# A change to a kernel

A Trainium2 kernel in raw Bass. Each change is traced through the code before it is run; then its result is given, and at the end why.

## The inputs

From the reference program:

~~~python
D_MODEL = 1024
BATCH = 1
SEQ = 512
DEPTH = 2
DEC_BATCH = 8
DEC_SEQ = 1
PAST_LEN = 2048
PAGE_SIZE = 128
N_A_LAYERS = DEPTH // 2
N_B_LAYERS = DEPTH - N_A_LAYERS
SSM_GROUP = 16
SSM_GROUPS = D_MODEL // SSM_GROUP
SSM_STATE = 64
DT_MIN = 0.001
DT_MAX = 0.1
N_HEADS = 16
QK_NOPE = 64
QK_ROPE = 32
V_HEAD = 64
Q_LORA = 512
KV_LORA = 256
ROPE_THETA = 10000.0
Q_BLOCK = 128
SM_SCALE = 1.0 / math.sqrt(QK_NOPE + QK_ROPE)
NEG_INF = -1e30
PEER_HEADS = 8
N_KEYS = 128
N_EXPERTS = N_KEYS * N_KEYS
PEER_D_KEY = 256
PEER_TOPK = 16
PEER_TOKEN_BLOCK = 128
EPS = 1e-6
kernel_name = "yoco_s5_mla_peer_adaln_step"
~~~

The reference program's inputs, by name, type and shape:

~~~text
x_prompt: float32 [1, 512, 1024]
x_sample: float32 [8, 1, 1024]
state_ssm_re: float32 [1, 8, 64, 64]
state_ssm_im: float32 [1, 8, 64, 64]
cache_kv_latent: float32 [160, 128, 256]
cache_k_rope: float32 [160, 128, 32]
page_table: int32 [8, 16]
c_prompt: float32 [1, 1024]
c_sample: float32 [8, 1024]
w_mod: float32 [2, 1024, 6144]
b_mod: float32 [2, 6144]
g_norm: float32 [2, 2, 1024]
ssm_a_re: float32 [1, 64, 64]
ssm_a_im: float32 [1, 64, 64]
ssm_log_dt: float32 [1, 64]
ssm_b_re: float32 [1, 64, 64, 16]
ssm_b_im: float32 [1, 64, 64, 16]
ssm_c_re: float32 [1, 64, 16, 64]
ssm_c_im: float32 [1, 64, 16, 64]
ssm_d: float32 [1, 1024]
ssm_w_glu: float32 [1, 1024, 2048]
w_mod_kv: float32 [1024, 2048]
b_mod_kv: float32 [2048]
g_kv_norm: float32 [1024]
w_dkv: float32 [1024, 256]
g_ckv: float32 [256]
w_kr: float32 [1024, 32]
w_ukv: float32 [256, 16, 128]
w_dq: float32 [1, 1024, 512]
g_cq: float32 [1, 512]
w_uq: float32 [1, 512, 1536]
w_o: float32 [1, 1024, 1024]
peer_w_q: float32 [2, 1024, 2048]
peer_keys: float32 [2, 8, 2, 128, 128]
peer_u: float32 [2, 16384, 1024]
peer_v: float32 [2, 16384, 1024]
w_mod_final: float32 [1024, 2048]
b_mod_final: float32 [2048]
g_final: float32 [1024]
~~~

## The kernel

This version passes the check below. Parts that the changes do not touch are left out, as marked.

~~~python
from contextlib import ExitStack
import numpy as np
import concourse.bass as bass
from concourse import mybir
F32 = mybir.dt.float32
I32 = mybir.dt.int32
U32 = mybir.dt.uint32
ALU = mybir.AluOpType
ACT = mybir.ActivationFunctionType
AX = mybir.AxisListType
P = 128
D = 1024
KD = D // P
SEQ = 512
NTILE = SEQ // P
NB = 8
NC9 = 1 + NB
EPS = 1e-6
G = 64
GP = 16
# ... lines 21 to 32 left out
NH = 16
NOPE = 64
ROPE = 32
QKD = NOPE + ROPE
VH = 64
QL = 512
KVL = 256
# ... lines 40 to 47 left out
def program(nc, a):
    with ExitStack() as ctx:
# ... lines 50 to 55 left out
        psum = ctx.enter_context(nc.psum_tensor("psum", [P, 8, 512], F32))
        def at(off, n, p0=0, p1=P):
            assert off + n <= ARENA, (off, n)
            return arena[p0:p1, off:off + n]
# ... lines 60 to 70 left out
        IDENT = o; o += P
# ... lines 72 to 76 left out
        STAT = o; o += 64
# ... lines 78 to 105 left out
        ident = at(IDENT, P)
# ... lines 107 to 145 left out
        stat = at(STAT, 64)
# ... lines 147 to 237 left out
        XT = o; o += 2 * D
# ... lines 239 to 242 left out
        PMOD = o; o += 6 * D
# ... lines 244 to 255 left out
        DOTS = LAMT
        IDXP = DOTS + 4 * P
        assert IDXP + 2 * P <= R32_END
        FMOD = o; o += 2 * D
        FG = o; o += D
        HSP = o; o += D
# ... lines 262 to 296 left out
        def sums_read(t):
            return sum(8 if k % 5 < 4 else 1 for k in range(t + 1))
# ... lines 299 to 328 left out
        s_yr = sem("peer_sum_read")
        s_xn = sem("peer_out_ready")
# ... lines 331 to 336 left out
            return PH if t % 5 < 4 else PH // 4
        def slots_of(t):
            return P if t % 5 < 4 else SGRP
        def slot_no(t, m):
            layer, b = divmod(t, 5)
            return layer * (NTILE * P + SGRP) + b * P + m
        ATTENTION_STEPS = [("asq", 0), ("amean", 1), ("aroot", 1), ("anorm", 2, 3), ("aturn", 4, 5),
                           ("acopy", 5, 6), ("adkv", 6, 7), ("adq", 8, 9, 10, 11), ("alsq", 9, 13),
# ... lines 345 to 362 stand in the diff
                extra[m0 + 7].append(("turn", t, 0))
                extra[m0 + 8].append(("turn", t, 1))
                extra[m0 + 9].append(("turned", t))
                if t % 5 == 4:
                    for k in range(KD):
                        extra[m0 + 11 + k].append(("squery", t, k))
                    for m, what in enumerate(("squeried", "sturn", "sturned", "sscore", "sscored")):
                        extra[m0 + 20 + 2 * m].append((what, t))
                    return
                for m in range(4):
                    for q in range(4):
                        extra[m0 + 11 + 5 * m + q].append(("query", t, m, q))
                    wait = 0 if t == t0 and m == 0 else 1
                    extra[m0 + 15 + wait + 5 * m].append(("queried", t, m))
                    extra[m0 + 15 + 3 * wait + 5 * m].append(("score", t, m))
                    extra[m0 + 15 + 5 * wait + 5 * m].append(("scored", t, m))
# ... lines 379 to 385 left out
            for b in range(5):
                t = t0 + b
                extra = [[] for _ in range(slots_of(t))]
                if b == 0:
                    for m, steps in enumerate(first[ahead:36]):
                        extra[m // 3 if layer else m // 5] += steps
                    for h in range(1, PH):
                        for part in range(6):
                            m = 6 * (h - 1) + part
                            m = 1 + m if layer or m < 6 else 7 + int(1.5 * (m - 6))
                            extra[m].append(("top", t0, h, part))
                        if h in (1, 3, 7):
                            h0 = {1: 1, 3: 2, 7: 4}[h]
                            extra[m].append(("shift", t0, h0, h + 1))
                            extra[m + 1].append(("exps", t0, h0, h + 1))
                            extra[m + 2].append(("gates", t0, h0, h + 1))
                    if layer == 0:
                        for u in range(4, len(UNITS)):
                            m = 4 * (u - 3) - 3
                            for piece in range(4):
                                extra[m + piece].append(("glu", u, piece))
                            extra[m + 4].append(("gate", u))
                            extra[m + 5].append(("gsum", u))
                        extra[100].append(("smods",))
                if t == 1:
                    for m in range(12):
                        extra[1 + int(1.3 * m)].append(("top", t, 6 + m // 6, m % 6))
                    extra[16].append(("shift", t, 6, 8))
                    extra[17].append(("exps", t, 6, 8))
# ... lines 415 to 422 stand in the diff
                if b < 4:
                    at_ = 58 if t == 0 else 40 if b == 0 else 10
                    prep(t + 1, extra, at_)
                    at_ += 22 if b < 3 else 30
                    gap = 1.25 if t == 0 else 1.3 if b == 0 else 1.5 if b == 3 else 1.75
                    heads = 6 if t == 0 else heads_of(t + 1)
                    for m in range(6 * heads):
                        extra[at_ + int(gap * m)].append(("top", t + 1, *divmod(m, 6)))
                    at_ += int(gap * 6 * heads)
                    extra[at_].append(("shift", t + 1, 0, heads))
                    extra[at_ + 1].append(("exps", t + 1, 0, heads))
                    extra[at_ + 2].append(("gates", t + 1, 0, heads))
                if layer == 0 and b >= 3:
                    for m in range(slots_of(t)):
                        extra[m] += beside[P * (b - 3) + m]
                for m in range(slots_of(t)):
                    plan += extra[m] + [("slot", t, m)]
            plan += [("out", t0 + 4, 0), ("added", t0 + 4)]
            if layer == 0:
                for steps in beside[P + SGRP:]:
# ... lines 443 to 455 left out
        KVC = KVL + ROPE
        o = FIXED_END
        WDKV = o; o += KD * KVC
        WDQ = o; o += KD * QL
        WUQ = o; o += (QL // P) * NH * QKD
        MMOD = o; o += 4 * D
        CSN = o; o += 5 * ROPE
        MASK = o; o += P
        SMASK = o; o += NB * NB
        SUB = o; o += 1 + NB
        GCKV = o; o += KVL
        GCQ = o; o += QL
# ... lines 468 to 471 left out
        QTM = o; o += NH * SEQ
# ... lines 473 to 478 left out
        CKVT = HTR
        KRT = CKVT + 2 * (SEQ + NB)
        o = KRT + SEQ + NB
        assert o <= PMOD
# ... lines 483 to 485 left out
        PP = o; o += 2 * SEQ
        PTT = o; o += 2 * SEQ
        OO = o; o += D
        OTT = o; o += D
        QTS = LAMT
        QLT = QTS + NH * NB
        SUMS = QLT + 2 * NB * 32
        assert SUMS + 32 <= R32_END
        CK0 = o; o += KVL * 16
        ROWK = KVL * 16
        ROWR = ROPE * 16
        CK = [CK0, QTM, QTM + ROWK + ROWR]
        AXB = FMOD
        MQ = AXB + D
        MCQ = MQ + NH * QKD
        assert MCQ + QL <= HSP
        KVR = [HSP + D + KVC, HSP + D]
        assert o <= KVR[0] and KVR[0] + KVC <= ARENA
        AMH = [PMOD, PMOD + D]
        AMHT = [PMOD + 3 * D, PMOD + 4 * D]
# ... lines 506 to 511 stand in the diff
        KRS = QTM + 2 * (ROWK + ROWR)
        PB = KRS + 2 * 512
        PTB = PB + 2 * 512
        ACC = PTB + 2 * 512
        assert ACC + NB * KVL <= WV
        KTS = KT
        assert KTS + 2 * 2 * PAST <= WO
        QRZ = PP
# ... lines 520 to 530 left out
        assert o <= PTT + 2 * SEQ
        wdkv = at(WDKV, KD * KVC).rearrange("p (k n) -> p k n", k=KD)
        wdq = at(WDQ, KD * QL).rearrange("p (k n) -> p k n", k=KD)
        wuq = at(WUQ, (QL // P) * NH * QKD).rearrange("p (k n) -> p k n", k=QL // P)
        kt_ = at(KT, NH * SEQ).rearrange("p (h t) -> p h t", h=NH)
        wo = at(WO, KD * D).rearrange("p (k n) -> p k n", k=KD)
        qtm = at(QTM, NH * SEQ).rearrange("p (h t) -> p h t", h=NH)
        qts = at(QTS, NH * NB).rearrange("p (h b) -> p h b", h=NH)
        qlt = at(QLT, 2 * NB * 32).rearrange("p (c b h) -> p c b h", c=2, b=NB)
        vv = at(VV, NTILE * NH * VH).rearrange("p (i n) -> p i n", i=NTILE)
        wkt = at(WKT, NH * KVL, 0, NOPE).rearrange("p (h c) -> p h c", h=NH)
        wk = at(WK, 2 * NH * NOPE).rearrange("p (c n) -> p c n", c=2)
        wv = at(WV, 2 * NH * VH).rearrange("p (c n) -> p c n", c=2)
        ckvt = at(CKVT, 2 * (SEQ + NB)).rearrange("p (c t) -> p c t", c=2)
        csn = at(CSN, 5 * ROPE).rearrange("p (i k m) -> p i k m", i=5, k=2)
        kts = [at(KTS + i * 2 * PAST, 2 * PAST).rearrange("p (c t) -> p c t", c=2) for i in range(2)]
        krs = [at(KRS + i * 512, 512) for i in range(2)]
        pb = [at(PB + i * 512, 512) for i in range(2)]
        ptb = [at(PTB + i * 512, 512) for i in range(2)]
        acc = at(ACC, NB * KVL).rearrange("p (b c) -> p b c", b=NB)
# ... lines 551 to 556 stand in the diff
        s_mm1 = sem("attention_mods_loaded")
        s_mmr = sem("attention_mods_ready")
        s_hin = sem("attention_inputs_ready")
        s_tx = sem("attention_inputs_transposed")
        s_txc = sem("attention_input_transposes_copied")
        s_pr = sem("latent_products")
        s_tl = sem("latents_transposed")
        s_tlc = sem("latent_transposes_copied")
        s_lsq = sem("latent_squares_ready")
        s_lmn = sem("latent_means_ready")
        s_lrt = sem("latent_roots_ready")
        s_kvr = sem("latents_ready")
        s_kvs = [sem(f"latents_stored{i}") for i in range(2)]
        s_qsp = sem("head_queries_spilled")
        s_q = sem("head_query_products")
        s_qc = sem("head_queries_copied")
        s_qr = sem("head_queries_rotated")
        s_tqh = sem("head_queries_transposed")
        s_tqhc = sem("head_transposes_copied")
# ... lines 576 to 617 left out
        def out_no(t):
            return t + 1 if t < 5 else 5 + 2 * (t - 5) + 1
        block = ctx.enter_context(nc.Block())
        @block.sync
        def _(sp):
# ... lines 623 to 690 left out
            sp.dma_start(at(PMOD, 2 * D), mod_dram[0:1, 3 * D:5 * D].partition_broadcast(P)).then_inc(s_pmod, 16)
# ... lines 692 to 708 left out
            def glu_beside_experts():
# ... lines 710 to 720 left out
                sp.dma_start(at(PMOD + 3 * D, 3 * D, 0, NB), mod_dram[1:NC9, 3 * D:6 * D]).then_inc(s_pmod, 16)
                sp.wait_ge(s_out, 32 + 48)
                sp.dma_start(at(HSP, D, 0, NB), a["g_norm"][1:2, :].partition_broadcast(NB)).then_inc(s_pmod, 16)
            def peer_loads(layer):
# ... lines 725 to 727 left out
                sp.dma_start(at(PMOD + 3 * D, 3 * D, 0, NB), mod_dram[1:NC9, c0:c0 + 3 * D]).then_inc(s_pmod, 16)
# ... lines 729 to 740 left out
            def peer_tiles(layer, x_in, xs_in, x_out, xs_out):
                stage = f"peer{layer}"
                def load(t):
                    b = t % 5
                    if t % 5 >= 2:
                        sp.wait_ge(s_xn, out_no(t - 2))
                    src = x_in[P * b:P * (b + 1)] if b < 4 else xs_in
                    sp.dma_start(at(XT + (t % 2) * D, D, 0, rows_of(t)), src).then_inc(s_rld[t % 2], 16)
                def store(t):
                    b = t % 5
                    sp.wait_ge(s_xn, out_no(t) + layer)
                    dst = x_out[P * b:P * (b + 1)] if b < 4 else xs_out
# ... lines 753 to 801 left out
            def mod_rows(rows, done):
                r = slice(0, 1) if rows == P else slice(1, NC9)
                for m, c0 in ((0, 12 * D), (2, 6 * D)):
                    src = mod_dram[r, c0:c0 + 2 * D]
                    sp.dma_start(at((MMOD if rows == P else SMOD) + m * D, 2 * D, 0, rows),
                                 src.partition_broadcast(P) if rows == P else src).then_inc(done, 16)
            def gains(rows):
                for m, src in enumerate((a["g_kv_norm"], a["g_norm"][2:3, :])):
                    sp.dma_start(at(AMHT[m] if rows == P else SGAIN + m * D, D, 0, rows),
                                 src.partition_broadcast(rows)).then_inc(s_mm1, 16)
            def rows_in(j):
                sp.wait_ge(s_rst[j % 2], row_no(STORES, "peer0", j))
                sp.dma_start(at(AXB, D), x2_dram[P * j:P * (j + 1)]).then_inc(s_rld[j % 2], 16)
            def latent_store(j):
                sp.wait_ge(s_kvr, 2 * j + 1)
                kvr = at(KVR[j % 2], KVC, 0, rows5(j))
                kd, rd = ((a["out_kv_p"][P * j:P * (j + 1)], a["out_kr_p"][P * j:P * (j + 1)]) if j < 4
                          else (a["out_kv_s"], a["out_kr_s"]))
                sp.dma_start(kd, kvr[:, 0:KVL]).then_inc(s_kvs[j % 2], 16)
                sp.dma_start(rd, kvr[:, KVL:KVC]).then_inc(s_kvs[j % 2], 16)
            def queries_spill(j):
                sp.wait_ge(s_tqhc, j + 1)
                sp.dma_start(q_dram[:, j], qstg[0:QKD]).then_inc(s_qsp, 16)
            def attention_weights():
# ... lines 826 to 830 left out
                for dst, src in ((CSN, "rope_mask"), (WDKV, "w_dkv"), (WDQ, "w_dq"), (WUQ, "w_uq")):
                    n_ = a[src].shape[1]
                    sp.dma_start(at(dst, n_), a[src]).then_inc(s_mw, 16)
                sp.dma_start(at(SUB + 1, NB).bitcast(I32), a["pages"]).then_inc(s_mw, 16)
                sp.dma_start(at(GCKV, KVL), a["g_ckv"].partition_broadcast(P)).then_inc(s_mw, 16)
                sp.dma_start(at(GCQ, QL), a["g_cq"].partition_broadcast(P)).then_inc(s_mw, 16)
# ... lines 837 to 852 left out
            def attention_sync():
# ... lines 854 to 856 left out
                sp.wait_ge(s_qsp, 48)
                for j in range(NTILE - 1):
                    sp.dma_start(qtm[0:QKD, :, P * j:P * (j + 1)], q_dram[:, j]).then_inc(s_lw, 16)
# ... lines 860 to 862 left out
                for dst, src, rows in ((WK, "w_k", P), (WV, "w_v", P), (WKT, "w_kt", NOPE)):
                    n_ = a[src].shape[1]
                    sp.dma_start(at(dst, n_, 0, rows), a[src]).then_inc(s_lw, 16)
                latent_store(4)
                sp.wait_ge(s_tqh, 5)
                sp.wait_ge(s_tlc, 10)
# ... lines 869 to 890 left out
            def attention_store(j):
                sp.wait_ge(s_x3, j + 1)
                dst = x3_dram[P * j:P * (j + 1)] if j < 4 else x3s_dram
                sp.dma_start(dst, at(MX + (j % 2) * D, D, 0, rows5(j))).then_inc(s_rst[j % 2], 16)
# ... lines 895 to 899 left out
        def _(pool):
            n = [0]
            def link(ins):
                n[0] += 1
                ins.then_inc(pool_step, 1)
                pool.wait_ge(pool_step, n[0])
            pool.memset(ones, 1.0).then_inc(s_const, 1)
            pool.wait_ge(s_tabs, 1)
            shape = [P, G, GP]
# ... lines 909 to 945 left out
            def attention_pool():
                pool.wait_ge(s_tqh, 5)
                pool.wait_ge(s_tlc, 10)
                pool.tensor_copy(kt_[NOPE:QKD], at(KRT, SEQ, NOPE, QKD).unsqueeze(1).to_broadcast([ROPE, NH, SEQ])
                                 ).then_inc(s_ktr, 1)
                rows = at(SUB + 1, NB).bitcast(I32)
# ... lines 952 to 974 left out
        def _(act):
            n = [0]
            def link(ins):
                n[0] += 1
                ins.then_inc(act_step, 1)
                act.wait_ge(act_step, n[0])
# ... lines 981 to 987 left out
            act.activation(small[7], small[6], ACT.Sin, scale=-1.0, bias=stat[:, 60:61]).then_inc(s_sin, 1)
# ... lines 989 to 1007 left out
            act.activation(at(MINB, D, 0, NB), at(TMP + D, D, 0, NB), ACT.Square,
                           accum_out=stat[0:NB, 4:5]).then_inc(s_sq, 1)
            act.wait_ge(s_ms, 1)
            act.activation(stat[:, 8:13], stat[:, 8:13], ACT.Sqrt).then_inc(s_rt, 1)
# ... lines 1012 to 1036 left out
            for gp in range(2):
                act.activation(hxv[0:64, gp], hpv[64 * gp:64 * gp + 64, 0], ACT.Copy).then_inc(s_hx, 1)
# ... lines 1039 to 1046 left out
            for j in (0, 2):
                act.wait_ge(s_zt, j + 1)
                act.activation(ztv[:, j], psum[:, 2 * j:2 * j + 2, :].rearrange(
                    "p b (k s c) -> p (b k) s c", k=4, s=2), ACT.Copy).then_inc(s_zc, 1)
# ... lines 1051 to 1058 left out
            act.activation(zts, psum[:, 6, 0:KD * NB].rearrange("p (k t) -> p k t", k=KD), ACT.Copy).then_inc(s_zc, 1)
            def peer_squares(t):
# ... lines 1061 to 1067 left out
                act.activation(psum[0:R, 4:6, :].rearrange("p b n -> p (b n)"), at(XT + (t % 2) * D, D, 0, R), ACT.Square,
                               accum_out=stat[0:R, t % 2:t % 2 + 1]).then_inc(s_sq, 1)
# ... lines 1070 to 1074 left out
            def peer_turned(t):
# ... lines 1076 to 1079 left out
                act.activation(htr[:, :, 0:R], psum[:, 4:6, :].rearrange("p b (k t) -> p (b k) t", k=4)[:, :, 0:R],
                               ACT.Copy).then_inc(s_ptc, 1)
            def peer_queried(t, m):
# ... lines 1083 to 1086 left out
                act.activation(qt[m % 2][:, :, 0:R],
                               psum[:, 4 + m % 2, :].rearrange("p (h t) -> p h t", h=4)[:, :, 0:R],
                               ACT.Copy).then_inc(s_pqc, 1)
            def peer_scored(t, m):
# ... lines 1091 to 1094 left out
                act.activation(ssb[0:R, 4 * m:4 * m + 4, :].rearrange("p h n -> p (h n)"),
                               psum[0:R, 6 + m % 2, :], ACT.Copy).then_inc(s_psc, 1)
            def sample_queried(t):
                act.wait_ge(s_pq, 4 * t + 2)
                act.wait_ge(s_ps, 4 * t)
                act.activation(at(QT, 512), psum[:, 4, :], ACT.Copy).then_inc(s_pqc, 2)
            def sample_turned(t):
                act.wait_ge(s_pq, 4 * t + 4)
                act.activation(at(QT + 512, 512), psum[:, 5, :], ACT.Copy).then_inc(s_pqc, 2)
# ... lines 1104 to 1113 left out
            def expert_weight(t, m):
# ... lines 1115 to 1128 left out
                act.activation(wcol, col, ACT.Copy, scale=gate_).then_inc(s_gl, 1)
                act.wait_ge(s_gl, 2 * n_ + 2)
                if t % 5 < 4:
                    act.activation(diag[:, n_ % RING, :], eye32, ACT.Copy, scale=wcol).then_inc(s_dg, 1)
                else:
                    act.activation(diag[:, n_ % RING, 0:NB], sel8, ACT.Copy, scale=wcol).then_inc(s_dg, 1)
            def final_squares(t):
                j, R = t - 5, rows_of(t)
                act.wait_ge(s_xn, out_no(t))
                act.activation(psum[0:R, 4:6, :].rearrange("p b n -> p (b n)"), at(HT + (t % 2) * D, D, 0, R), ACT.Square,
                               accum_out=stat[0:R, 40 + j:41 + j]).then_inc(s_sq, 1)
            def final_roots(t):
                j, R = t - 5, rows_of(t)
                act.wait_ge(s_ms, norm_no("final", j))
                act.activation(stat[0:R, 45 + j:46 + j], stat[0:R, 45 + j:46 + j], ACT.Sqrt).then_inc(s_rt, 1)
            def peer_act(layer):
                for what, *which in PLAN[layer]:
# ... lines 1146 to 1175 left out
                    elif what == "acopy":
                        input_copies(*which)
                    elif what == "alsq":
                        latent_squares(*which)
                    elif what == "alroot":
                        latent_roots(*which)
                    elif what == "alcopy":
                        latent_copies(*which)
                    elif what == "aqcopy":
                        query_copies(*which)
                    elif what == "ahcopy":
                        head_copies(*which)
            def rows_at(j):
                return at(AXB, D) if j < 3 else at(HT + D, D) if j == 3 else at(HT, D, 0, NB)
            def input_squares(j, _):
                R = rows5(j)
                if j < 3:
                    act.wait_ge(s_rld[j % 2], row_no(LOADS, "attention", j))
                else:
                    act.wait_ge(s_xn, out_no(j))
                if j == 0:
                    act.wait_ge(s_mmr, 1)
                if j < 3:
                    if j:
# ... lines 1200 to 1207 stand in the diff
                act.wait_ge(s_ms, norm_no("attention", j))
                act.activation(stat[0:R, 17:18], stat[0:R, 17:18], ACT.Sqrt).then_inc(s_rt, 1)
# ... lines 1210 to 1235 stand in the diff
                    link(act.activation(ckvt[:, :, cols], psum[:, 6, 0:2 * P].rearrange(
                        "p (c t) -> p c t", c=2)[:, :, 0:R], ACT.Copy))
                    act.activation(at(KRT + P * j, R, NOPE, QKD), psum[NOPE:QKD, 6, 2 * P:2 * P + R], ACT.Copy
                                   ).then_inc(s_tlc, 1)
                else:
                    if j == 0:
                        act.wait_ge(s_g, exp_no(4, 0))
                    else:
                        act.wait_ge(s_q, j)
                    act.activation(at(MCQT, QL).rearrange("p (k t) -> p k t", k=4)[:, :, 0:R],
                                   psum[:, 7, :].rearrange("p (k t) -> p k t", k=4)[:, :, 0:R], ACT.Copy
                                   ).then_inc(s_tlc, 1)
# ... lines 1248 to 1253 stand in the diff
                R = rows5(j)
                act.wait_ge(s_tqh, j + 1)
                if j == 0:
                    act.wait_ge(s_idx, 8 * 5)
                elif j < 3:
                    act.wait_ge(s_qsp, 16 * j)
# ... lines 1260 to 1266 stand in the diff
                act.wait_ge(s_ql, 1)
                act.wait_ge(s_qz, 1)
                act.activation(qlt[:, :, :, 0:NH].rearrange("p c b h -> p c h b"),
                               psum[:, 5, 0:2 * NH * NB].rearrange("p (c h b) -> p c h b", c=2, h=NH), ACT.Copy
                               ).then_inc(s_qlc, 1)
                for h in range(0, NH, 2):
                    act.wait_ge(s_ktp, h // 2 + 1)
                    act.activation(kt_[0:NOPE, h, :], psum[0:NOPE, h // 2 % 4, :], ACT.Copy).then_inc(s_kta, 1)
                for n_ in range(NTILE * NH):
# ... lines 1276 to 1280 left out
                    act.activation(at(PP + (n_ % 2) * SEQ, w), psum[:, n_ % 2, 0:w], ACT.Exp, scale=SM_SCALE,
                                   bias=stat[:, 32 + n_ % 2:33 + n_ % 2], accum_out=at(SUMS + n_ % 16, 1)
# ... lines 1283 to 1288 left out
                for b in range(NB):
# ... lines 1290 to 1292 left out
                    act.activation(pb[b % 2], psum[:, 4 + b % 2, :], ACT.Exp, scale=SM_SCALE,
                                   bias=at(NM + b, 1), accum_out=at(LSUM + b, 1)).then_inc(s_ce, 1)
# ... lines 1295 to 1298 left out
                    act.activation(acc[:, b, :], psum[:, 7, 0:KVL], ACT.Copy).then_inc(s_col, 1)
# ... lines 1300 to 1308 left out
            def cache_copy(b, n_):
# ... lines 1310 to 1315 left out
                dst = kts[b % 2][:, n_ % 2, 512 * (n_ // 2):512 * (n_ // 2 + 1)] if n_ < 8 else krs[b % 2]
                act.activation(dst, psum[:, group % 4, :], ACT.Copy).then_inc(s_cta, 1)
# ... lines 1318 to 1321 left out
        def _(dve):
            n = [0]
            def link(ins):
                n[0] += 1
                ins.then_inc(vec, 1)
                dve.wait_ge(vec, n[0])
# ... lines 1328 to 1334 left out
            def stt(out, x, s, y, op0, op1):
                link(dve.scalar_tensor_tensor(out=out, in0=x, scalar=s, in1=y, op0=op0, op1=op1))
# ... lines 1337 to 1385 left out
            shape = [P, G, GP]
# ... lines 1387 to 1419 left out
            for gp in range(2):
                rows = slice(64 * gp, 64 * gp + 64)
# ... lines 1422 to 1425 left out
            dve.tensor_scalar(stat[:, 61:62], stat[:, 60:61], 1.0, None, ALU.mult).then_inc(s_clr, 1)
# ... lines 1427 to 1433 left out
            dve.tensor_scalar(stat[:, 8:13], stat[:, 0:5], 1.0 / D, EPS, ALU.mult, ALU.add).then_inc(s_ms, 1)
# ... lines 1435 to 1453 left out
            for r in range(NR):
# ... lines 1455 to 1457 left out
                for k in range(2):
                    for gp in range(2):
                        src = ps[64 * k:64 * k + 64, :, gp:4:2, :]
                        rows = slice(64 * gp, 64 * gp + 64)
# ... lines 1462 to 1494 left out
            dve.tensor_copy(stat[:, 61:62], stat[:, 60:61]).then_inc(s_scd, 1)
# ... lines 1496 to 1531 left out
            def glu_sum(u):
# ... lines 1533 to 1538 left out
                for c in quarters:
                    rows = slice(0, P) if j < 4 else slice(32 * c, 32 * c + NB)
# ... lines 1541 to 1585 left out
            def best16(chains, half):
# ... lines 1587 to 1589 left out
                for m, step in enumerate(steps[0:3] if half == 0 else steps[3:5]):
                    for c in chains:
# ... lines 1592 to 1594 left out
                        step(*c).then_inc(vec, 1)
# ... lines 1596 to 1658 left out
            def expert_dot(t, m):
# ... lines 1660 to 1666 left out
                dve.scalar_tensor_tensor(out=u, in0=u, scalar=1.0, in1=h, op0=ALU.mult, op1=ALU.mult,
                                         accum_out=at(DOTS + (t % 2) * 2 * P + m, 1)).then_inc(s_dots, 1)
            def peer_out(t, i):
# ... lines 1670 to 1672 left out
                for c in range(2):
                    r, cols = slice(32 * i, 32 * i + 32), 512 * c
                    if t % 5 < 4:
                        dve.tensor_tensor(at(HT + (t % 2) * D + cols, 512, r.start, r.stop), acc_of(t, i, c),
                                          at(PMOD + 2 * D + cols, 512, r.start, r.stop), ALU.mult).then_inc(s_yr, 1)
                if t % 5 == 4:
                    dve.tensor_tensor(at(HT + (t % 2) * D, D, 0, R), psum[64 * (t % 2):64 * (t % 2) + R, 0:2, :].rearrange("p b n -> p (b n)"),
                                      at(PMOD + 5 * D, D, 0, R), ALU.mult).then_inc(s_yr, 1)
            def peer_added(t):
                R = rows_of(t)
                y, x = at(HT + (t % 2) * D, D, 0, R), at(XT + (t % 2) * D, D, 0, R)
                dve.wait_ge(s_yr, sums_read(t))
                dve.tensor_tensor(y, y, x, ALU.add).then_inc(s_xn, 1)
# ... lines 1686 to 1708 left out
            def final_shifted(t):
                j, R = t - 5, rows_of(t)
                y = at(FOUT, D, 0, R)
                dve.tensor_tensor(y, y, at(FMOD if j < 4 else FMODS, D, 0, R), ALU.add).then_inc(s_xn, 1)
# ... lines 1713 to 1758 left out
            def rotate(x1, x2, cos, sin, shape):
                n_ = shape[1] * shape[2] if len(shape) == 3 else shape[1]
                t = [at(ROT + i * 256, n_, 0, shape[0]) for i in range(4)]
                if len(shape) == 3:
                    t = [v_.rearrange("p (h m) -> p h m", h=shape[1]) for v_ in t]
                both(*[dve.tensor_tensor(t_, x, y, ALU.mult)
                       for t_, x, y in zip(t, (x1, x2, x1, x2), (cos, sin, sin, cos))])
                return t
# ... lines 1767 to 1777 left out
            def input_means(j, _):
                R = rows5(j)
                dve.wait_ge(s_sq, norm_no("attention", j))
                dve.tensor_scalar(stat[0:R, 17:18], stat[0:R, 16:17], 1.0 / D, EPS, ALU.mult, ALU.add).then_inc(s_ms, 1)
            def input_norms(j, m):
                R = rows5(j)
                x = at(AXB, D) if j < 3 else at(HT + D, D) if j == 3 else at(HT, D, 0, NB)
                mods = MMOD if j < 4 else SMOD
                st = stat[0:R, 17:18]
# ... lines 1787 to 1800 stand in the diff
            def latents(j, part):
                R = rows5(j)
# ... lines 1803 to 1834 stand in the diff
                dve.wait_ge(s_mw, 144)
                pages = at(SUB + 1, NB)
                link(dve.tensor_copy(at(ROT, NB), pages.bitcast(I32)))
                dve.tensor_scalar(pages.bitcast(I32), at(ROT, NB), 8.0, at(SUB, 1), ALU.mult, ALU.add
                                  ).then_inc(s_pix, 1)
                dve.wait_ge(s_tqhc, 5)
                dve.memset(at(QLT, 2 * NB * 32), 0.0).then_inc(s_qz, 1)
                for h in range(1, NH, 2):
                    dve.wait_ge(s_ktp, h // 2 + 1)
                    dve.tensor_copy(kt_[0:NOPE, h, :], psum[NOPE:P, h // 2 % 4, :]).then_inc(s_ktv, 1)
# ... lines 1845 to 1849 left out
                for n_ in range(NTILE * NH + 1):
                    if n_ < NTILE * NH:
# ... lines 1852 to 1854 left out
                        nm = stat[:, 32 + n_ % 2:33 + n_ % 2]
# ... lines 1856 to 1859 left out
                    if n_ >= 1:
# ... lines 1861 to 1866 left out
                        dve.tensor_copy(at(PTT + (m % 2) * SEQ, w), psum[:, 2 + m % 2, 0:w]).then_inc(s_Tc, 1)
# ... lines 1868 to 1874 left out
                for j in range(4):
                    dve.tensor_copy(qrz[32 * j:32 * j + 32, :, j, 0:NH],
                                    qts[NOPE:QKD].rearrange("p h b -> p b h")).then_inc(s_rq, 1)
# ... lines 1878 to 1899 left out
            def cache_copy(b, n_):
# ... lines 1901 to 1906 left out
                dst = kts[b % 2][:, n_ % 2, 512 * (n_ // 2):512 * (n_ // 2 + 1)] if n_ < 8 else krs[b % 2]
                dve.tensor_copy(dst, psum[:, group % 4, :]).then_inc(s_ctv, 1)
            def new_scores():
                shape = [NB, NB, 32]
# ... lines 1911 to 1973 left out
        def _(pe):
# ... lines 1975 to 2149 left out
            def expert_value(t, m):
                R, n_ = rows_of(t), slot_no(t, m)
                r, last = n_ % RING, m == slots_of(t) - 1
                if m == 0 and t >= 2:
                    pe.wait_ge(s_yr, sums_read(t - 2))
                pe.wait_ge(s_dg, n_ + 1)
                if t % 5 < 4:
                    for c in range(2):
                        for i in range(4):
                            rows = slice(32 * i, 32 * i + 32)
                            ins = pe.matmul(acc_of(t, i, c), diag[rows, r, :],
                                            ring[r][rows, D + 512 * c:D + 512 * (c + 1)],
# ... lines 2162 to 2170 left out
            def peer_pe(layer):
                for what, *which in PLAN[layer]:
                    if what == "turn":
                        peer_turn(*which)
                    elif what == "glu":
                        glu_piece(*which)
                    elif what == "aturn":
                        input_transposes(*which)
                    elif what == "adkv":
                        latent_products(which[0], 0, which[1], 2)
                    elif what == "adq":
                        latent_products(which[0], 1, which[1], 4)
                    elif what == "alturn":
# ... lines 2184 to 2189 stand in the diff
                        peer_query(*which)
                    elif what == "score":
                        peer_score(*which)
                    elif what == "squery":
                        sample_query(*which)
                    elif what == "sturn":
                        sample_turn(*which)
                    elif what == "sscore":
                        sample_score(*which)
                    elif what == "slot":
                        expert_value(*which)
            def input_transposes(j, m):
# ... lines 2202 to 2210 stand in the diff
                                       h[:, P * k:P * (k + 1)], ident[0:R, 0:R])
                ins.then_inc(s_tx, 1)
            def latent_products(j, m, piece, pieces):
                R = rows5(j)
                w, n_ = ((wdkv, KVC), (wdq, QL))[m]
                if piece == 0:
                    if j == 0:
                        pe.wait_ge(s_mw, 144)
                    pe.wait_ge(s_txc, 2 * j + m + 1)
                for k in range(KD // pieces * piece, KD // pieces * (piece + 1)):
                    ins = pe.matmul(psum[0:R, 4 + m, 0:n_], mht[m][:, k, 0:R], w[:, k, :], start=(k == 0),
# ... lines 2222 to 2230 stand in the diff
                    for c in range(2):
                        pe.transpose(psum[:, 6, P * c:P * c + R], kvr[:, P * c:P * (c + 1)], ident[0:R, 0:R])
                    ins = pe.transpose(psum[0:QKD, 6, 2 * P:2 * P + R], kvr[:, KVC - QKD:KVC], ident[0:R, 0:R])
                else:
                    for k in range(QL // P):
                        ins = pe.transpose(psum[:, 7, P * k:P * k + R], at(MCQ + P * k, P, 0, R), ident[0:R, 0:R])
                ins.then_inc(s_tl, 1)
            def head_queries(j, piece):
                R = rows5(j)
                if piece == 0:
                    pe.wait_ge(s_tlc, 2 * j + 2)
                cqt = at(MCQT, QL).rearrange("p (k t) -> p k t", k=4)
                c = piece // 2
                for k in range(2 * (piece % 2), 2 * (piece % 2) + 2):
                    ins = pe.matmul(psum[0:R, 4 + c, :], cqt[:, k, 0:R], wuq[:, k, 512 * c:512 * (c + 1)],
                                    start=(k == 0), stop=(k == QL // P - 1))
                if piece == 5:
                    ins.then_inc(s_q, 1)
            def head_transposes(j, part):
                R = rows5(j)
                if part == 0:
                    pe.wait_ge(s_qr, j + 1)
                for h in range(8 * part, 8 * part + 8):
                    ins = pe.transpose(psum[0:QKD, 4 + h // 4, P * (h % 4):P * (h % 4) + R],
                                       at(MQ + QKD * h, QKD, 0, R), ident[0:R, 0:R])
                if part:
                    ins.then_inc(s_tqh, 1)
            def attention_pe():
                pe.wait_ge(s_lw, LATE_HEADS)
                pe.wait_ge(s_tqhc, 5)
# ... lines 2261 to 2265 left out
                pe.wait_ge(s_tlc, 10)
# ... lines 2267 to 2357 left out
                pe.transpose(psum[0:NB, 4, P:2 * P], at(LSUM, NB), ident).then_inc(s_mg, 1)
                pe.wait_ge(s_mg, 4)
                pe.transpose(psum[:, 5, 0:NB], at(EX, P, 0, NB), ident[0:NB, 0:NB]).then_inc(s_mg, 1)
# ... lines 2361 to 2376 left out
            def cache_turn(b, n_):
# ... lines 2378 to 2383 left out
                for j in range(4):
                    if n_ < 8:
                        rows = at(ck + (4 * (n_ // 2) + j) * KVL + P * (n_ % 2), P)
                    else:
                        rows = at(CKR[b % 3] + j * P, P)
# ... lines 2389 to 2427 left out
def host_inputs(i):
# ... lines 2429 to 2440 left out
    cols = [twice(i["ssm_a_re"][0].T), twice(i["ssm_a_im"][0].T), np.broadcast_to(i["ssm_log_dt"][0][None], (P, G))]
# ... lines 2442 to 2491 left out
    for n, shape in outs.items():
# ... lines 2493 to 2500 left out
~~~

## The check

Each version is built for the chip and then run in the instruction-level simulator with its race detector on. The run must end, and the outputs must be finite and agree with the reference within bounds. A version can fail by a data race, a semaphore race, a deadlock, NaN or inf, wrong values, a read of memory that it has not written, or a refusal by the build. The simulator fills memory that was never written with NaN and refuses most reads of bytes that still belong to an earlier tile. The race detector takes semaphore waits and drains, with what follows from them, as order. Queue order serves between TensorE's matmuls and transposes, except in the row-tile case below; on another engine it does not order a compute instruction's write after an earlier compute instruction's read, whatever the distance. It also counts as data races, when nothing orders them, two engines on one PSUM bank and 32-partition quadrant, reads included; two matmuls from different row tiles of one tiling mode into one bank and quadrant; and two Pool instructions in which different Q7 cores both read or both write the same 16 partitions, the cores being counted from each operand's start partition. A wait on an engine's compute instruction covers its earlier compute instructions. Most reads of SBUF or PSUM bytes last written under another tensor's name are refused, padding included.

## Change 1, to the kernel above

~~~diff
--- before.py
+++ after.py
@@ -345,18 +345,24 @@
                            ("almean", 14), ("alroot", 14), ("alat", 15, 16), ("alturn", 16, 17),
                            ("alcopy", 17, 18), ("auq", 19, 20, 21, 22, 23, 24), ("aqcopy", 25),
                            ("arot", 26, 27), ("ahturn", 28, 29), ("ahcopy", 30)]
+        SAMPLE_STEPS = [("asq", 0), ("amean", 0), ("aroot", 0), ("anorm", 2, 3), ("aturn", 3, 4), ("acopy", 4, 5),
+                        ("sadkq", 6), ("alsq", 8, 9), ("almean", 10), ("alroot", 10), ("alat", 11, 12),
+                        ("alturn", 13, 14), ("alcopy", 14, 15), ("sauq", 20), ("aqcopy", 21), ("arot", 22, 23),
+                        ("sahturn", 25), ("ahcopy", 26)]
         def peer_plan(layer):
             t0 = 5 * layer
             plan = []
             beside = [[] for _ in range(256)]
             if layer == 0:
                 beside[44].append(("amods", P, 1))
-                beside[145].insert(0, ("amods", NB, 2))
-                for j, m0 in enumerate((46, 73, 100, 134, 161)):
+                beside[138].append(("amods", NB, 2))
+                for j, m0 in enumerate((46, 73, 100, 132)):
                     for step, *ms in ATTENTION_STEPS:
-                        early = j == 4 and step in ("asq", "amean", "aroot", "anorm")
                         for i, m in enumerate(ms):
-                            beside[146 + m if early else m0 + m].append((step, j, i))
+                            beside[m0 + m].append((step, j, i))
+                for step, *ms in SAMPLE_STEPS:
+                    for i, m in enumerate(ms):
+                        beside[138 + m].append((step, 4, i))
             def prep(t, extra, m0):
                 for m, what in enumerate(("squares", "means", "roots", "norm", "shifted")):
                     extra[m0 + m].append((what, t))
@@ -415,8 +421,8 @@
                     extra[18].append(("gates", t, 6, 8))
                 if b:
                     for i in range(4):
-                        extra[1 + i].append(("out", t - 1, i))
-                    extra[5].append(("added", t - 1))
+                        extra[1 + i // 2 if t == 4 else 1 + i].append(("out", t - 1, i))
+                    extra[3 if t == 4 else 5].append(("added", t - 1))
                     if layer:
                         for m, what in enumerate(("fsquares", "fmeans", "froots", "final", "shifted_out")):
                             extra[min(6 + m, slots_of(t) - 1)].append((what, t - 1))
@@ -506,6 +512,14 @@
         MCQT = CAND
         ROT = MODB
         QSTG = SSB
+        SMH = [HSP, AXB]
+        SMHT = KRT + SEQ + NB
+        SCQT = SMHT + 2 * KD * NB
+        assert SCQT + QL // P * NB <= PMOD
+        SMQ = QSTG
+        SMCQ = QSTG + QL
+        SJUNK = QSTG + 2 * QL
+        HG = NH // 4
         SMOD = RINGP + 4 * 2 * D
         SGAIN = RINGP
         CKR = [MHT + D, CK[1] + ROWK, CK[2] + ROWK]
@@ -551,6 +565,8 @@
         qrz = at(QRZ, NB * P).rearrange("p (b j h) -> p b j h", b=NB, j=4)
         olt = at(OLT, 2 * NH * NB).rearrange("p (c h b) -> p c h b", c=2, h=NH)
         mht = [at(AMHT[i], D).rearrange("p (k t) -> p k t", k=KD) for i in range(2)]
+        smht = at(SMHT, 2 * KD * NB).rearrange("p (m k t) -> p m k t", m=2, k=KD)
+        scqt = at(SCQT, QL // P * NB).rearrange("p (k t) -> p k t", k=QL // P)
         qstg = at(QSTG, NH * P).rearrange("p (h t) -> p h t", h=NH)
         q_dram = nc.dram_tensor("head_queries", (QKD, NTILE - 1, NH, P), F32, kind="Internal").ap()
         s_mw = sem("attention_weights_loaded")
@@ -1200,8 +1216,8 @@
                         act.wait_ge(s_pr, 2 * j)
                     junk = at(AMHT[0], D)
                 else:
-                    act.wait_ge(s_xn, out_no(3))
-                    junk = at(XT + D, D, 0, R)
+                    act.wait_ge(s_qsp, 48)
+                    junk = at(SJUNK, D, 0, R)
                 act.activation(junk, rows_at(j), ACT.Square, accum_out=stat[0:R, 16:17]).then_inc(s_sq, 1)
             def input_roots(j, _):
                 R = rows5(j)
@@ -1210,26 +1226,46 @@
             def input_copies(j, m):
                 R = rows5(j)
                 act.wait_ge(s_tx, 2 * j + m + 1)
+                if j == 4:
+                    act.activation(smht[:, m], psum[:, 0, 64 * m:64 * m + KD * NB].rearrange(
+                        "p (k t) -> p k t", k=KD), ACT.Copy).then_inc(s_txc, 1)
+                    return
                 if j:
                     act.wait_ge(s_pr, 2 * (j - 1) + m + 1)
                 act.activation(mht[m][:, :, 0:R], psum[:, 4 + 2 * m:6 + 2 * m, :].rearrange(
                     "p b (k t) -> p (b k) t", k=4)[:, :, 0:R], ACT.Copy).then_inc(s_txc, 1)
             def latent_squares(j, m):
                 R = rows5(j)
-                act.wait_ge(s_pr, 2 * j + m + 1)
+                act.wait_ge(s_pr, 2 * j + (m + 1 if j < 4 else 2))
+                n_ = (KVL, QL)[m]
+                if j == 4:
+                    rows = slice(32 * m, 32 * m + NB)
+                    act.activation(at(SJUNK + 512 * m, n_, rows.start, rows.stop), psum[rows, 1, 0:n_], ACT.Square,
+                                   accum_out=stat[rows, 18 + m:19 + m]).then_inc(s_lsq, 1)
+                    return
                 if j:
                     act.wait_ge(s_tqh, j)
-                n_ = (KVL, QL)[m]
                 act.activation(at(MQ + 512 * m, n_, 0, R), psum[0:R, 4 + m, 0:n_], ACT.Square,
                                accum_out=stat[0:R, 18 + m:19 + m]).then_inc(s_lsq, 1)
             def latent_roots(j, _):
                 R = rows5(j)
                 act.wait_ge(s_lmn, j + 1)
+                R = P if j == 4 else R
                 act.activation(stat[0:R, 20:22], stat[0:R, 20:22], ACT.Sqrt).then_inc(s_lrt, 1)
             def latent_copies(j, m):
                 R = rows5(j)
                 cols = slice(P * j, P * j + R)
                 act.wait_ge(s_tl, 2 * j + m + 1)
+                if j == 4 and m:
+                    act.activation(scqt, psum[:, 2, 64:64 + QL // P * NB].rearrange("p (k t) -> p k t", k=QL // P),
+                                   ACT.Copy).then_inc(s_tlc, 1)
+                    return
+                if j == 4:
+                    link(act.activation(ckvt[:, :, cols], psum[:, 2, 0:2 * NB].rearrange("p (c t) -> p c t", c=2),
+                                        ACT.Copy))
+                    act.activation(at(KRT + P * j, R, NOPE, QKD), psum[NOPE:QKD, 2, 2 * NB:3 * NB], ACT.Copy
+                                   ).then_inc(s_tlc, 1)
+                    return
                 if m == 0:
                     if j == 0:
                         act.wait_ge(s_ps, 20)
@@ -1248,6 +1284,9 @@
             def query_copies(j, _):
                 R = rows5(j)
                 act.wait_ge(s_q, j + 1)
+                if j == 4:
+                    act.activation(at(SMQ, HG * QKD), psum[:, 3, 0:HG * QKD], ACT.Copy).then_inc(s_qc, 1)
+                    return
                 act.activation(at(MQ, NH * QKD, 0, R), psum[0:R, 4:7, :].rearrange("p b n -> p (b n)"), ACT.Copy
                                ).then_inc(s_qc, 1)
             def head_copies(j, _):
@@ -1260,7 +1299,12 @@
                 else:
                     act.wait_ge(s_xn, 5)
                     act.wait_ge(s_mmr, 2)
-                dst = qstg[0:QKD] if j < 3 else qtm[0:QKD, :, P * j:P * (j + 1)] if j == 3 else qts[0:QKD]
+                if j == 4:
+                    act.activation(qts[0:QKD].rearrange("p (g h) b -> p g h b", g=4),
+                                   psum[0:QKD, 0, :].rearrange("p (h g t) -> p g h t", h=HG, g=4)[:, :, :, 0:NB],
+                                   ACT.Copy).then_inc(s_tqhc, 1)
+                    return
+                dst = qstg[0:QKD] if j < 3 else qtm[0:QKD, :, P * j:P * (j + 1)]
                 act.activation(dst, psum[0:QKD, 4:8, :].rearrange("p b (h t) -> p (b h) t", h=4)[:, :, 0:R],
                                ACT.Copy).then_inc(s_tqhc, 1)
             def attention_act():
@@ -1787,14 +1831,17 @@
                 if m == 0:
                     dve.wait_ge(s_rt, norm_no("attention", j))
                     link(dve.reciprocal(st, st))
-                if j:
+                if 0 < j < 4:
                     dve.wait_ge(s_tx, 2 * (j - 1) + m + 1)
-                h = at(AMH[m], D, 0, R)
+                if j == 4:
+                    dve.wait_ge(s_yr, sums_read(4))
+                h = at((AMH if j < 4 else SMH)[m], D, 0, R)
                 stt(h, x, st, at(mods + (2 * m + 1) * D, D, 0, R), ALU.mult, ALU.mult)
                 dve.tensor_tensor(h, h, at(mods + 2 * m * D, D, 0, R), ALU.add).then_inc(s_hin, 1)
             def latent_means(j, _):
                 R = rows5(j)
                 dve.wait_ge(s_lsq, 2 * j + 2)
+                R = P if j == 4 else R
                 link(dve.tensor_scalar(stat[0:R, 20:21], stat[0:R, 18:19], 1.0 / KVL, EPS, ALU.mult, ALU.add))
                 dve.tensor_scalar(stat[0:R, 21:22], stat[0:R, 19:20], 1.0 / QL, EPS, ALU.mult, ALU.add
                                   ).then_inc(s_lmn, 1)
@@ -1803,32 +1850,36 @@
                 m_ = ROPE // 2
                 if part == 0:
                     dve.wait_ge(s_lrt, j + 1)
-                    link(dve.reciprocal(stat[0:R, 20:22], stat[0:R, 20:22]))
+                    all_ = P if j == 4 else R
+                    link(dve.reciprocal(stat[0:all_, 20:22], stat[0:all_, 20:22]))
                     kvr = at(KVR[j % 2], KVC, 0, R)
+                    kv = psum[0:R, 4 if j < 4 else 1, 0:KVC]
                     if j >= 2:
                         dve.wait_ge(s_kvs[j % 2], 32 * (j // 2))
                         dve.wait_ge(s_tl, 2 * (j - 2) + 1)
-                    stt(kvr[:, 0:KVL], psum[0:R, 4, 0:KVL], stat[0:R, 20:21], at(GCKV, KVL, 0, R), ALU.mult, ALU.mult)
-                    t = rotate(psum[0:R, 4, KVL:KVL + m_], psum[0:R, 4, KVL + m_:KVC], csn[0:R, j, 0], csn[0:R, j, 1],
-                               [R, m_])
+                    stt(kvr[:, 0:KVL], kv[:, 0:KVL], stat[0:R, 20:21], at(GCKV, KVL, 0, R), ALU.mult, ALU.mult)
+                    t = rotate(kv[:, KVL:KVL + m_], kv[:, KVL + m_:KVC], csn[0:R, j, 0], csn[0:R, j, 1], [R, m_])
                     tt(kvr[:, KVL:KVL + m_], t[0], t[1], ALU.subtract)
                     dve.tensor_tensor(kvr[:, KVL + m_:KVC], t[2], t[3], ALU.add).then_inc(s_kvr, 1)
                     dve.wait_ge(s_kvr, 2 * j + 1)
                 else:
-                    dve.scalar_tensor_tensor(out=at(MCQ, QL, 0, R), in0=psum[0:R, 5, 0:QL], scalar=stat[0:R, 21:22],
-                                             in1=at(GCQ, QL, 0, R), op0=ALU.mult, op1=ALU.mult).then_inc(s_kvr, 1)
+                    p0, p1 = (0, R) if j < 4 else (32, 32 + NB)
+                    dve.scalar_tensor_tensor(out=at(MCQ if j < 4 else SMCQ, QL, p0, p1),
+                                             in0=psum[p0:p1, 5 if j < 4 else 1, 0:QL], scalar=stat[p0:p1, 21:22],
+                                             in1=at(GCQ, QL, p0, p1), op0=ALU.mult, op1=ALU.mult).then_inc(s_kvr, 1)
                     dve.wait_ge(s_kvr, 2 * j + 2)
             def head_rotations(j, part):
                 R, m_ = rows5(j), ROPE // 2
-                q3 = at(MQ, NH * QKD, 0, R).rearrange("p (h n) -> p h n", h=NH)
+                R, heads = (R, NH) if j < 4 else (P, HG)
+                q3 = at(MQ if j < 4 else SMQ, heads * QKD, 0, R).rearrange("p (h n) -> p h n", h=heads)
                 x1, x2 = q3[:, :, NOPE:NOPE + m_], q3[:, :, NOPE + m_:QKD]
-                shape = [R, NH, m_]
+                shape = [R, heads, m_]
                 if part == 0:
                     dve.wait_ge(s_qc, j + 1)
                     cos, sin = (csn[0:R, j, i].unsqueeze(1).to_broadcast(shape) for i in range(2))
                     rotate(x1, x2, cos, sin, shape)
                 else:
-                    t = [at(ROT + i * 256, NH * m_, 0, R).rearrange("p (h m) -> p h m", h=NH) for i in range(4)]
+                    t = [at(ROT + i * 256, heads * m_, 0, R).rearrange("p (h m) -> p h m", h=heads) for i in range(4)]
                     tt(x1, t[0], t[1], ALU.subtract)
                     dve.tensor_tensor(x2, t[2], t[3], ALU.add).then_inc(s_qr, 1)
             def attention_dve():
@@ -2184,6 +2235,12 @@
                         latent_transposes(*which)
                     elif what == "auq":
                         head_queries(*which)
+                    elif what == "sadkq":
+                        sample_latent_products()
+                    elif what == "sauq":
+                        sample_head_queries()
+                    elif what == "sahturn":
+                        sample_head_transposes()
                     elif what == "ahturn":
                         head_transposes(*which)
                     elif what == "query":
@@ -2202,9 +2259,15 @@
                 R = rows5(j)
                 if j == 0:
                     pe.wait_ge(s_psc, 20)
-                elif m == 0:
+                elif m == 0 and j < 4:
                     pe.wait_ge(s_tqhc, j)
                 pe.wait_ge(s_hin, 2 * j + m + 1)
+                if j == 4:
+                    for k in range(KD):
+                        ins = pe.transpose(psum[:, 0, 64 * m + NB * k:64 * m + NB * (k + 1)],
+                                           at(SMH[m] + P * k, P, 0, NB), ident[0:NB, 0:NB])
+                    ins.then_inc(s_tx, 1)
+                    return
                 h = at(AMH[m], D, 0, R)
                 for k in range(KD):
                     ins = pe.transpose(psum[:, 4 + 2 * m + k // 4, P * (k % 4):P * (k % 4) + R],
@@ -2222,9 +2285,42 @@
                                     stop=(k == KD - 1))
                 if piece == pieces - 1:
                     ins.then_inc(s_pr, 1)
+            def sample_latent_products():
+                pe.wait_ge(s_txc, 10)
+                for k in range(KD):
+                    pe.matmul(psum[0:NB, 1, 0:KVC], smht[:, 0, k, :], wdkv[:, k, :], start=(k == 0),
+                              stop=(k == KD - 1))
+                    ins = pe.matmul(psum[32:32 + NB, 1, 0:QL], smht[:, 1, k, :], wdq[:, k, :], start=(k == 0),
+                                    stop=(k == KD - 1))
+                ins.then_inc(s_pr, 2)
+            def sample_head_queries():
+                pe.wait_ge(s_tlc, 10)
+                for k in range(QL // P):
+                    for g in range(4):
+                        ins = pe.matmul(psum[32 * g:32 * g + NB, 3, 0:HG * QKD], scqt[:, k, :],
+                                        wuq[:, k, HG * QKD * g:HG * QKD * (g + 1)], start=(k == 0),
+                                        stop=(k == QL // P - 1))
+                ins.then_inc(s_q, 1)
+            def sample_head_transposes():
+                pe.wait_ge(s_qr, 5)
+                for h in range(HG):
+                    ins = pe.transpose(psum[0:QKD, 0, P * h:P * (h + 1)], at(SMQ + QKD * h, QKD), ident)
+                ins.then_inc(s_tqh, 1)
             def latent_transposes(j, m):
                 R = rows5(j)
                 pe.wait_ge(s_kvr, 2 * j + m + 1)
+                if j == 4:
+                    kvr = at(KVR[0], KVC, 0, NB)
+                    if m == 0:
+                        for c in range(2):
+                            pe.transpose(psum[:, 2, NB * c:NB * (c + 1)], kvr[:, P * c:P * (c + 1)], ident[0:NB, 0:NB])
+                        ins = pe.transpose(psum[0:QKD, 2, 2 * NB:3 * NB], kvr[:, KVC - QKD:KVC], ident[0:NB, 0:NB])
+                    else:
+                        for k in range(QL // P):
+                            ins = pe.transpose(psum[:, 2, 64 + NB * k:64 + NB * (k + 1)],
+                                               at(SMCQ + P * k, P, 32, 32 + NB), ident[32:32 + NB, 32:32 + NB])
+                    ins.then_inc(s_tl, 1)
+                    return
                 if m == 0:
                     pe.wait_ge(s_txc, 2 * j + 2)
                     kvr = at(KVR[j % 2], KVC, 0, R)
~~~

### Trace

1. Hunks, in order.
- Plan: new `SAMPLE_STEPS` for j=4 at `beside[138 + m]`; j=3 moves from base 134 to 132; `("amods", NB, 2)` moves from 145 to 138.
- Plan, t=4: `out(3, i)` at extra 1..2, `added(3)` at extra 3.
- Addresses: `SMH=[HSP, AXB]`, `SMHT`, `SCQT` after KRT, `SMQ`/`SMCQ`/`SJUNK` in QSTG, `HG=4`; views `smht`, `scqt`.
- ACT: squares junk and `s_qsp` wait; copies for j=4 from banks 0, 1, 2, 3; roots on P rows; head copy to `qts`.
- DVE: norms into SMH after `s_yr`; means and reciprocals on P rows; latents from bank 1; rotation on P rows, 4 heads.
- PE: j=4 transposes in bank 0, products in bank 1, latent transposes in bank 2, queries in bank 3, head transposes in bank 0.

2. Plan position. Does `dve.wait_ge(s_yr, sums_read(4))` hang? sums_read(4) = 4*8+1 = 33, and the 33rd increment is `peer_out(4)`, later than the slots of t=4. The value of SGRP is left out. The old plan put `asq` of j=4 at 146, where ACT waits `s_xn` 5, so slots end by 146; `min(6 + m, slots_of(t) - 1)` only has a purpose when slots_of is at most 10; 8 tokens x 8 heads x 16 / 128 = 8 slots. With 8, index 138 follows `("out", t0 + 4, 0)` and `added`, so `anorm` at 140 finds 33. No cycle here.

3. j=3 at 132: `asq` waits `s_xn` out_no(3)=4. `out(3, 0..3)` sit at extra 1,1,2,2 and `added(3)` at 3, that is 131. Ordered before 132. The new wait `s_qsp` 48 needs `queries_spill(2)`, which waits `s_tqhc` 3, from `ahcopy` of j=2 at 130. ACT meets that first. Where sync issues the spill is in left-out lines; a sync order that put it behind `store(4)` would hang, but nothing printed shows that.

4. Junk: `SJUNK` = QSTG+1024, D wide, ends at QSTG+2048 = NH*P. With spill 2 complete, the DMA no longer reads it. For j=4 the second squares use SJUNK+512, rows 32:40, width 512, inside.

5. SMH: does the write to HSP overtake `expert_dot(4)` reads? `s_yr` 33 follows PE's last slot, which follows the diag and so the dots. Closed by that wait. AXB was last read by j=2; those `stt` are linked and the ACT read passed through `s_sq`. Closed.

6. Statistics. Column 16 is rewritten by ACT after its `s_ms` wait for j=3; column 17 after linked `stt` reads. P-row means read columns 18 and 19 in rows that j=3 wrote for all 128 partitions, so finite. P-row Sqrt and reciprocal read what DVE just wrote.

7. Bank 0, transposes for j=4. PE m=0 writes `psum[:, 0, 0:64]` and increments `s_tx` to 9. ACT `input_copies(4, 0)` waits `s_tx` 9 and reads `psum[:, 0, 0:64]`. PE m=1 writes `psum[:, 0, 64:128]` after only `pe.wait_ge(s_hin, 10)`. Is the ACT read of m=0 ordered before it?
The PE wait on `s_tqhc` is now limited to `m == 0 and j < 4`. `s_hin` 10 comes from DVE `input_norms(4, 1)`; its waits are `s_yr` 33 and the links on `vec`, neither depending on `s_txc` 9. Between `aturn(4,0)` at 141 and `aturn(4,1)` at 142, PE has j=3's `adq` piece 2, (132+10=142); `latent_products` waits only at piece 0. DVE has no j=3 step at 141. Nothing makes PE wait for the copy.
The columns are disjoint, but the Trainium skill's PSUM page says a collision is judged by bank x 32-partition quadrant, not address, for a TensorE write against a ScalarE read. Both touch all four quadrants of bank 0. For j<4 the two halves used banks 4-5 and 6-7, so each copy had its own banks. The race stands.

8. Bank 1: rows 0:8 and 32:40 are separate quadrants, so each start clears only its own bits. Both `latent_squares` wait `s_pr` 10, after the last matmul (`s_pr` gains 2 there). DVE reads after `s_lmn`/`s_lrt`, hence after ACT. Closed. PE's writes here come after `s_txc` 10, and `peer_out(4)` has read the bank through `s_yr`.

9. Bank 2. PE m=0 writes columns 0:24, `s_tl` 9; ACT reads them after `s_tl` 9. PE m=1 writes columns 64:96 after `pe.wait_ge(s_kvr, 10)`. DVE raises `s_kvr` to 10 after `s_kvr` 9, waiting on neither `s_tl` 9 nor the ACT copy. This is the same fault. Further, m=0 reads rows 0:8 (row tile 0) and m=1 reads rows 32:40 (row tile 32), K=8 in both, into one bank and the same quadrants; TensorE queue order does not serve across row tiles. The tiling page's caution, repeated in the PSUM page, is that software must order those. `s_tl` 9 is not waited on by DVE or PE between them. A second conflict stands.

10. Bank 3: four groups at quadrant starts 0, 32, 64, 96, 384 columns each, one bank, K=128. Legal. The copy takes all 128 rows; rows 8:32 of each quadrant appear to hold old sums of earlier tiles (acc_of is left out), in which case they are finite. The copy waits `s_q` 5.

11. Head transposes: column P*h + 32*g + t holds head 4g+h, and the copy's `p g h b` view agrees. Bank 0 is rewritten after `s_qr` 5, behind both ACT copies through `s_txc` 10. Whether `csn[0:P, 4]` holds the angle in every quadrant lies in left-out host code.

12. Weighing. The first new conflict met is PE `input_transposes(4, 1)` against ACT `input_copies(4, 0)` in bank 0, unordered whatever the timing; bank 2 repeats it, with the row-tile conflict as well. A sync-order hang or a wrong rope row rests only on unseen lines. The forecast is a data race.

Verdict before the run: it fails with a data race (chance of passing: 5 in 100).

### Result

The version failed with a data race.

~~~text
PsumBankConflict: PSUM bank conflict (core 0): PE WRITE(psum) and the earlier Activation READ(psum) both use PSUM bank 0, partitions 0-31, and nothing orders them: the earlier instruction is Activation instruction #1877 and engine PE is only synchronized with Activation instructions through #1875.
Prior Instruction I-8456 : ACT Activation wait:S[attention_inputs_transposed]>=9 out=[dt.float32@arena_set+38504:[[53200, 128], [1, 64]]] in=[dt.float32@psum_set:[[4096, 128], [1, 64]], 0, 1, 0] func=ActivationFunctionType.Copy  update:S[attention_input_transposes_copied]++1
Current Instruction I-26019 :  PE Matmult wait:S[attention_inputs_ready]>=10 out=[dt.float32@psum_set+64:[[4096, 128], [1, 8]]] in=[dt.float32@arena_set:[[53200, 8], [1, 8]], dt.float32@arena_set+48512:[[53200, 8], [1, 128]]] start_tensor_calc=True stop_tensor_calc=True is_transpose=True tile_size=(32, 128) tile_position=(0, 0) 
~~~

## Trying a fix

Step 7 found this: #1877, waiting `attention_inputs_transposed` 9, is `input_copies(4, 0)`; PE's write at `psum_set+64` is `input_transposes(4, 1)`, waiting only `s_hin` 10. Step 9's bank 2 pair needs the same wait. `head_rotations(4, 0)` likewise rewrites `ROT` without waiting for `head_rotations(3, 1)`.

~~~diff
--- before.py
+++ after.py
@@ -1877,4 +1877,6 @@
                 if part == 0:
                     dve.wait_ge(s_qc, j + 1)
+                    if j == 4:
+                        dve.wait_ge(s_qr, 4)
                     cos, sin = (csn[0:R, j, i].unsqueeze(1).to_broadcast(shape) for i in range(2))
                     rotate(x1, x2, cos, sin, shape)
@@ -2263,4 +2265,6 @@
                     pe.wait_ge(s_tqhc, j)
                 pe.wait_ge(s_hin, 2 * j + m + 1)
+                if j == 4 and m:
+                    pe.wait_ge(s_txc, 9)
                 if j == 4:
                     for k in range(KD):
@@ -2317,4 +2321,5 @@
                         ins = pe.transpose(psum[0:QKD, 2, 2 * NB:3 * NB], kvr[:, KVC - QKD:KVC], ident[0:NB, 0:NB])
                     else:
+                        pe.wait_ge(s_tlc, 9)
                         for k in range(QL // P):
                             ins = pe.transpose(psum[:, 2, 64 + NB * k:64 + NB * (k + 1)],
~~~

`s_txc` 9 follows ACT's bank 0 read. `s_tlc` 9 follows both bank 2 copies and, through `s_tl` 9, the row-tile-0 transposes. `s_qr` 4 closes DVE's reads of `ROT` before the shorter sample rotation rewrites them. Each awaited increment comes from a step that does not need the waiting instruction, so no cycle is expected. Stale rows in bank 3, the `csn` rows and the use of the `SMHT` space rest on unprinted lines and remain the risk. Chance of passing: 77 in 100.

The patched version passed the check.

The run confirms that the patched version passes in the check; it was not run on a chip. The `s_txc` 9 wait cures the reported fault. Bank 2 needs its own wait, `s_tlc` 9, and not `s_txc` 9: by the printed waits it orders the m=1 transposes there after both ACT copies of m=0 and after the m=0 transposes of the other row tile. The wait on `s_qr` 4 orders the uses of `ROT`. No run tested either of these two waits alone. Given up is the overlap of the sample row block's m=1 transposes with the copies of m=0, in banks 0 and 2; the packed banks stay.

## Why change 1 failed

The rule that decides the case is the check's own: two engines on one PSUM bank and 32-partition quadrant, reads included, must be ordered, even where their columns are disjoint. In the kernel before the change the halves had banks 4-5 and 6-7 (`4 + 2 * m`), and the next row block's first transpose waited for `s_tqhc`. A chip would be harmed too when the accesses overlap: the Trainium skill's PSUM page reports that a TensorE write against a ScalarE read on one bank and quadrant raises `PSUM_COLLISION` and mostly returns wrong data (not run here).

The trace in hindsight. The forecast before the run of change 1 was right, and step 7 decided it. One detail of step 6 is false: the reciprocal reads what ACT's Sqrt wrote, not what DVE wrote; the `s_lrt` wait orders it, so nothing follows from the slip. Step 1 also lists bank 1 among the banks that ACT copies from for j=4; ACT only squares what it reads there, and step 8 treats that read correctly. The trace also missed a likely further race, which no run shows: `head_rotations(3, 1)` at 159 reads `ROT` in its last, unlinked instruction, and `rotate` of `head_rotations(4, 0)` at 160 overwrites `ROT` after a wait on `s_qc` 5, which by the printed waits does not imply `s_qr` 4. The patched version's wait on `s_qr` 4 orders that pair. Step 9's conflicts in bank 2, with ACT's copy and between row tiles, are likely real by the printed waits, but no run shows them; the wait on `s_tlc` 9 orders both. The pass settles the doubts kept there: the `s_qsp` 48 wait of step 3 does not hang, and the stale rows of step 10 and the `csn` doubt of step 11 do no harm in the check. Steps 2, 3, 10 and 11 leaned in part on left-out lines: SGRP, the spill's place, `acc_of`, the host tables.

To carry over. When a change packs two halves of a pipeline that had separate PSUM banks into the same quadrants of one bank, check that the second half's PE write is ordered after the other engine's read of the first half; disjoint columns do not help.
